# Decay-row construction in the delta-rule front: the cumulative gate rows are built by per-chunk matmuls on the Tensor engine instead of a Vector-engine product and one wide matmul

A Trainium2 kernel in raw Bass, reviewed for correctness before it was run.

## The reference

~~~python
import math
import jax
import jax.numpy as jnp
from jax import lax
import numpy as np
D_MODEL = 1024
BATCH = 1
SEQ = 512
DEPTH = 2
DN_HEADS = 8
DN_HEAD_DIM = 128
DN_WIDTH = DN_HEADS * DN_HEAD_DIM
DN_CONV = 5
DN_CHUNK = 64
SW_HEADS = 16
SW_KV_HEADS = 4
SW_HEAD_DIM = 64
SW_WINDOW = 128
SW_BLOCK = 128
ROPE_THETA = 10000.0
FFN_HIDDEN = ((8 * D_MODEL // 3 + 255) // 256) * 256
DN_ALPHA = (2.0 * DEPTH) ** 0.25
DN_BETA = (8.0 * DEPTH) ** -0.25
LN_EPS = 1e-5
RMS_EPS = 1e-6
COL_SIZES = (
    3 * DN_WIDTH,
    DN_WIDTH,
    2 * DN_HEADS,
    2 * DN_HEADS,
    SW_HEADS * SW_HEAD_DIM,
    SW_KV_HEADS * SW_HEAD_DIM,
    SW_KV_HEADS * SW_HEAD_DIM,
    2 * D_MODEL,
)
IN_COLS = sum(COL_SIZES)
kernel_name = "hybrid_deltanet_swa_deepnorm_encoder"
def layer_norm(x, g, b):
    xf = x.astype(jnp.float32)
    mu = jnp.mean(xf, axis=-1, keepdims=True)
    var = jnp.mean(jnp.square(xf - mu), axis=-1, keepdims=True)
    y = (xf - mu) * lax.rsqrt(var + LN_EPS) * g.astype(jnp.float32) + b.astype(jnp.float32)
    return y.astype(x.dtype)
def l2_normalize(x):
    xf = x.astype(jnp.float32)
    return xf * lax.rsqrt(jnp.sum(xf * xf, axis=-1, keepdims=True) + RMS_EPS)
def depthwise_conv_centred(x, w):
    c = x.shape[-1]
    half = DN_CONV // 2
    return lax.conv_general_dilated(
        x, w[:, None, :].astype(x.dtype), window_strides=(1,),
        padding=[(half, half)], dimension_numbers=("NWC", "WIO", "NWC"),
        feature_group_count=c)
def rope_tables(seq_len):
    half = SW_HEAD_DIM // 2
    inv_freq = ROPE_THETA ** (-jnp.arange(half, dtype=jnp.float32) / half)
    pos = jnp.arange(seq_len, dtype=jnp.float32)
    ang = pos[:, None] * inv_freq[None, :]
    return jnp.cos(ang), jnp.sin(ang)
def apply_rope(x, cos, sin):
    x1, x2 = jnp.split(x, 2, axis=-1)
    c = cos[None, :, None, :].astype(x.dtype)
    s = sin[None, :, None, :].astype(x.dtype)
    return jnp.concatenate([x1 * c - x2 * s, x2 * c + x1 * s], axis=-1)
def chunk_gated_delta_rule(q, k, v, g, beta):
    b_, t_, h_, dk = q.shape
    dv = v.shape[-1]
    n_chunks = t_ // DN_CHUNK
    f32 = jnp.float32
    def chunks(a):
        a = a.astype(f32).reshape((b_, n_chunks, DN_CHUNK, h_) + a.shape[3:])
        return jnp.moveaxis(a, 3, 1)
    q, k, v, beta = chunks(q), chunks(k), chunks(v), chunks(beta)
    g = jnp.cumsum(chunks(g), axis=-1)
    idx = jnp.arange(DN_CHUNK)
    lower_incl = idx[:, None] >= idx[None, :]
    strict = idx[:, None] > idx[None, :]
    decay = jnp.exp(jnp.where(lower_incl, g[..., :, None] - g[..., None, :], -jnp.inf))
    kk = jnp.einsum("bhnid,bhnjd->bhnij", k, k)
    eye = jnp.eye(DN_CHUNK, dtype=f32)
    lmat = jnp.where(strict, beta[..., :, None] * kk * decay, 0.0) + eye
    t_inv = lax.linalg.triangular_solve(
        lmat, jnp.broadcast_to(eye, lmat.shape), left_side=True, lower=True,
        unit_diagonal=True)
    u = jnp.einsum("bhnij,bhnjd->bhnid", t_inv, v * beta[..., None])
    w = jnp.einsum("bhnij,bhnjd->bhnid", t_inv, k * (beta * jnp.exp(g))[..., None])
    qk = jnp.einsum("bhnid,bhnjd->bhnij", q, k) * decay
    q_dec = q * jnp.exp(g)[..., None]
    g_last = g[..., -1]
    k_dec = k * jnp.exp(g_last[..., None] - g)[..., None]
    xs = tuple(jnp.moveaxis(a, 2, 0) for a in (u, w, qk, q_dec, k_dec, g_last))
    def step(state, inp):
        u_n, w_n, qk_n, qd_n, kd_n, gl_n = inp
        v_new = u_n - jnp.einsum("bhcd,bhde->bhce", w_n, state)
        o_n = (jnp.einsum("bhcd,bhde->bhce", qd_n, state)
               + jnp.einsum("bhij,bhje->bhie", qk_n, v_new))
        state = (state * jnp.exp(gl_n)[..., None, None]
                 + jnp.einsum("bhcd,bhce->bhde", kd_n, v_new))
        return state, o_n
    s0 = jnp.zeros((b_, h_, dk, dv), f32)
    _, o = lax.scan(step, s0, xs)
    return jnp.transpose(o, (1, 0, 3, 2, 4)).reshape(b_, t_, h_, dv)
def windowed_gqa_sink(q, k, v, sinks):
    b_, t_, hq, d = q.shape
    hkv = k.shape[2]
    grp = hq // hkv
    nb = t_ // SW_BLOCK
    pad = ((0, 0), (SW_BLOCK, SW_BLOCK), (0, 0), (0, 0))
    def bands(a):
        ab = jnp.pad(a, pad).reshape(b_, nb + 2, SW_BLOCK, hkv, d)
        return jnp.concatenate([ab[:, :-2], ab[:, 1:-1], ab[:, 2:]], axis=2)
    kb, vb = bands(k), bands(v)
    qb = q.reshape(b_, nb, SW_BLOCK, hkv, grp, d)
    s = jnp.einsum("bnqhgd,bnkhd->bnhgqk", qb, kb).astype(jnp.float32) * (d ** -0.5)
    blk = jnp.arange(nb)[:, None, None] * SW_BLOCK
    qpos = blk + jnp.arange(SW_BLOCK)[None, :, None]
    kpos = blk - SW_BLOCK + jnp.arange(3 * SW_BLOCK)[None, None, :]
    valid = (jnp.abs(qpos - kpos) <= SW_WINDOW) & (kpos >= 0) & (kpos < t_)
    s = jnp.where(valid[None, :, None, None], s, -jnp.inf)
    sink = jnp.broadcast_to(
        sinks.astype(jnp.float32).reshape(hkv, grp)[None, None, :, :, None, None],
        s.shape[:-1] + (1,))
    p = jax.nn.softmax(jnp.concatenate([s, sink], axis=-1), axis=-1)[..., :-1]
    o = jnp.einsum("bnhgqk,bnkhd->bnqhgd", p.astype(v.dtype), vb)
    return o.reshape(b_, t_, hq * d)
def token_mixing(x, w_in, conv_w, a_log, dt_bias, dn_norm_w, sinks,
                 w_branch_a, w_branch_b, w_out, cos, sin):
    b_, t_, _ = x.shape
    proj = jnp.einsum("btd,de->bte", x, w_in)
    offs = [sum(COL_SIZES[:i + 1]) for i in range(len(COL_SIZES) - 1)]
    qkv_dn, z, b_dn, a_dn, q_sw, k_sw, v_sw, gates = jnp.split(proj, offs, axis=-1)
    qkv_dn = jax.nn.silu(depthwise_conv_centred(qkv_dn, conv_w))
    q_dn, k_dn, v_dn = [a.reshape(b_, t_, DN_HEADS, DN_HEAD_DIM)
                        for a in jnp.split(qkv_dn, 3, axis=-1)]
    q_dn = l2_normalize(q_dn) * (DN_HEAD_DIM ** -0.5)
    k_dn = l2_normalize(k_dn)
    beta = jax.nn.sigmoid(b_dn.astype(jnp.float32)).reshape(b_, t_, 2, DN_HEADS)
    g = -jnp.exp(a_log.astype(jnp.float32)) * jax.nn.softplus(
        a_dn.astype(jnp.float32).reshape(b_, t_, 2, DN_HEADS) + dt_bias.astype(jnp.float32))
    o_fwd = chunk_gated_delta_rule(q_dn, k_dn, v_dn, g[:, :, 0], beta[:, :, 0])
    flip = lambda a: jnp.flip(a, axis=1)
    o_bwd = flip(chunk_gated_delta_rule(flip(q_dn), flip(k_dn), flip(v_dn),
                                        flip(g[:, :, 1]), flip(beta[:, :, 1])))
    o_dn = o_fwd + o_bwd
    o_dn = (o_dn * lax.rsqrt(jnp.mean(o_dn * o_dn, axis=-1, keepdims=True) + RMS_EPS)
            * dn_norm_w.astype(jnp.float32)
            * jax.nn.silu(z.astype(jnp.float32)).reshape(b_, t_, DN_HEADS, DN_HEAD_DIM))
    o_dn = o_dn.reshape(b_, t_, DN_WIDTH).astype(x.dtype)
    q_sw = apply_rope(q_sw.reshape(b_, t_, SW_HEADS, SW_HEAD_DIM), cos, sin)
    k_sw = apply_rope(k_sw.reshape(b_, t_, SW_KV_HEADS, SW_HEAD_DIM), cos, sin)
    v_sw = v_sw.reshape(b_, t_, SW_KV_HEADS, SW_HEAD_DIM)
    o_sw = windowed_gqa_sink(q_sw, k_sw, v_sw, sinks)
    gate_a, gate_b = jnp.split(jax.nn.sigmoid(gates), 2, axis=-1)
    merged = (gate_a * jnp.einsum("bte,ed->btd", o_dn, w_branch_a)
              + gate_b * jnp.einsum("bte,ed->btd", o_sw, w_branch_b))
    return jnp.einsum("btd,de->bte", merged, w_out)
def swiglu_ffn(x, w_gate_up, w_down):
    gu = jnp.einsum("btd,df->btf", x, w_gate_up)
    gate, up = jnp.split(gu, 2, axis=-1)
    return jnp.einsum("btf,fd->btd", jax.nn.silu(gate) * up, w_down)
def setup_inputs(seed: int = 0) -> dict:
    key = jax.random.key(seed)
    ks = jax.random.split(key, 20)
    f32 = jnp.float32
    nrm = lambda k, shape, scale: jax.random.normal(k, shape, f32) * scale
    x = jax.random.normal(ks[0], (BATCH, SEQ, D_MODEL), f32)
    w_in = nrm(ks[1], (DEPTH, D_MODEL, IN_COLS), D_MODEL ** -0.5)
    conv_w = nrm(ks[2], (DEPTH, DN_CONV, 3 * DN_WIDTH), DN_CONV ** -0.5)
    a_log = jnp.log(jax.random.uniform(ks[3], (DEPTH, 2, DN_HEADS), f32, 1.0, 16.0))
    dt = jnp.exp(jax.random.uniform(ks[4], (DEPTH, 2, DN_HEADS), f32,
                                    math.log(1e-3), math.log(1e-1)))
    dt_bias = dt + jnp.log(-jnp.expm1(-dt))
    dn_norm_w = 1.0 + nrm(ks[5], (DEPTH, DN_HEAD_DIM), 0.02)
    sinks = nrm(ks[6], (DEPTH, SW_HEADS), 0.5)
    w_branch_a = nrm(ks[7], (DEPTH, DN_WIDTH, D_MODEL), DN_WIDTH ** -0.5)
    w_branch_b = nrm(ks[8], (DEPTH, SW_HEADS * SW_HEAD_DIM, D_MODEL),
                     (SW_HEADS * SW_HEAD_DIM) ** -0.5)
    w_out = nrm(ks[9], (DEPTH, D_MODEL, D_MODEL), D_MODEL ** -0.5 * DN_BETA)
    ln1_g = 1.0 + nrm(ks[10], (DEPTH, D_MODEL), 0.02)
    ln1_b = nrm(ks[11], (DEPTH, D_MODEL), 0.02)
    w_gate_up = nrm(ks[12], (DEPTH, D_MODEL, 2 * FFN_HIDDEN), D_MODEL ** -0.5)
    w_down = nrm(ks[13], (DEPTH, FFN_HIDDEN, D_MODEL), FFN_HIDDEN ** -0.5 * DN_BETA)
    ln2_g = 1.0 + nrm(ks[14], (DEPTH, D_MODEL), 0.02)
    ln2_b = nrm(ks[15], (DEPTH, D_MODEL), 0.02)
    return {"x": x, "w_in": w_in, "conv_w": conv_w, "a_log": a_log,
            "dt_bias": dt_bias, "dn_norm_w": dn_norm_w, "sinks": sinks,
            "w_branch_a": w_branch_a, "w_branch_b": w_branch_b, "w_out": w_out,
            "ln1_g": ln1_g, "ln1_b": ln1_b, "w_gate_up": w_gate_up,
            "w_down": w_down, "ln2_g": ln2_g, "ln2_b": ln2_b}
def reference(x, w_in, conv_w, a_log, dt_bias, dn_norm_w, sinks, w_branch_a,
              w_branch_b, w_out, ln1_g, ln1_b, w_gate_up, w_down, ln2_g, ln2_b):
    cos, sin = rope_tables(x.shape[1])
    for l in range(DEPTH):
        mix = token_mixing(x, w_in[l], conv_w[l], a_log[l], dt_bias[l], dn_norm_w[l],
                           sinks[l], w_branch_a[l], w_branch_b[l], w_out[l], cos, sin)
        x = layer_norm(DN_ALPHA * x + mix, ln1_g[l], ln1_b[l])
        x = layer_norm(DN_ALPHA * x + swiglu_ffn(x, w_gate_up[l], w_down[l]), ln2_g[l], ln2_b[l])
    return x
_drawn_inputs = setup_inputs
def setup_inputs(seed=0):
    import zlib
    import numpy as np
    out = dict(_drawn_inputs(seed))
    spreads = {}
    factors = {'dn_norm_w': 8.0, 'sinks': 8.0}
    for name, (base, spread) in spreads.items():
        noise = np.random.default_rng([zlib.crc32(name.encode()), seed]).standard_normal(out[name].shape)
        drawn = base * np.exp(spread * noise) if base else spread * noise
        out[name] = jnp.asarray(drawn.astype(out[name].dtype))
    for name, factor in factors.items():
        out[name] = (out[name] * factor).astype(out[name].dtype)
    return out
~~~

## The kernel before

This version passed the check below.

Parts that the change does not touch are left out, as marked.

~~~python
from contextlib import ExitStack
import numpy as np
import concourse.bass as bass
from concourse import mybir
F32 = mybir.dt.float32
F32R = mybir.dt.float32r
BF16 = mybir.dt.bfloat16
F16 = mybir.dt.float16
I32 = mybir.dt.int32
ALU = mybir.AluOpType
ACT = mybir.ActivationFunctionType
AX_X = mybir.AxisListType.X
P = 128
SEQ = 512
D = 1024
DEPTH = 2
CHUNKS = SEQ // P
KT = D // P
HEADS = 8
CONV = 5
MID = CONV // 2
GROUPS = 4
HD = 64
GQ = 4
SWC = 1536
FF = 2816
FT = FF // P
ALPHA = (2.0 * DEPTH) ** 0.25
LN_EPS = 1e-5
RMS_EPS = 1e-6
ATT_SCALE = HD ** -0.5
NEG_BIG = 1.0e30
E_SCALE = 1024.0
LEVELS = (1, 2, 4, 8, 16, 32, 64)
U_QKV = 3 * HEADS
U_DELTA = 2 * HEADS
U_SW = SWC // 512 * (KT // 2)
U_ATT = HEADS
U_MERGE = 2 * KT
U_OUT = KT
U_GU = 2 * FT
U_DOWN = FT
UNITS = U_QKV + U_DELTA + U_SW + U_ATT + U_MERGE + U_OUT + U_GU + U_DOWN
PAIRS = UNITS // 2
SLOTS = 3
AT_QKV = 0
AT_DELTA = AT_QKV + U_QKV // 2
AT_SW = AT_DELTA + U_DELTA // 2
AT_ATT = AT_SW + U_SW // 2
AT_MERGE = AT_ATT + U_ATT // 2
AT_OUT = AT_MERGE + U_MERGE // 2
AT_GU = AT_OUT + U_OUT // 2
AT_DOWN = AT_GU + U_GU // 2
C_ID = 0
C_TRIF = P
C_TRIB = 2 * P
C_ONES = 3 * P
C_LOW = 4 * P
C_UP = C_LOW + len(LEVELS) * P
C_COS = C_UP + len(LEVELS) * P
C_SIN = C_COS + CHUNKS * HD // 2
C_ALL = C_SIN + CHUNKS * HD // 2
T_G, T_NEG_CUM, T_EG, T_NEG_EG, T_BETA, T_NEG_BETA = range(6)
BARRIERS = 4
LN_STEPS = 36
LN_SUMMED = (1, 6, 13, 20)
LN_VARIANCE = (5, 12, 19, 24)
LN_NORMED = (10, 17, 26, 28)
SMALL = 8
def trunk(nc, x_in, stream, w_ba, conv_w, a_log, dt_bias, dn_norm, sinks, ln_rows, ln_cols, consts, out):
    with ExitStack() as ctx:
# ... lines 72 to 78 left out
        def sem(name):
            return ctx.enter_context(nc.semaphore(name))
        PS = ctx.enter_context(nc.psum_tensor("PS", [P, 8, 512], F32))
# ... lines 82 to 106 left out
        KB = 1024
# ... lines 108 to 126 left out
        QKT = [[head_buf(f"QKT{s}{r}", blk) for r in range(2)] for s in range(2)]
        DT = [head_buf(f"DT{r}", blk) for r in range(2)]
        YF = [head_buf(f"YF{r}", blk) for r in range(2)]
        NAh = [head_buf(f"NAh{r}", blk, F16) for r in range(2)]
        NAT, NAl, V, TMP, X, Y = ([], [], [], [], [], [])
        for r in range(2):
            at = work[0]
# ... lines 134 to 138 left out
            Y.append(head_buf(f"Y{r}", blk, F16))
            TMP.append(place(f"TMP{r}", blk, F32, at))
        S = [[head_buf(f"S{r}{odd}", [P, P]) for odd in range(2)] for r in range(2)]
        R = [head_buf(f"R{r}", [P, P]) for r in range(2)]
        VN = [head_buf(f"VN{r}", [P, P]) for r in range(2)]
        VS = [head_buf(f"VS{r}", [P, P]) for r in range(2)]
        O1 = [head_buf(f"O1{r}", [P, P]) for r in range(2)]
        OT = [head_buf(f"OT{r}", [P, P]) for r in range(2)]
        ht = [head_buf(f"ht{s}", [P, 6, 2, CHUNKS]) for s in range(2)]
        egl = [[head_buf(f"egl{s}{r}", [P, CHUNKS]) for r in range(2)] for s in range(2)]
        bdl = [[head_buf(f"bdl{s}{r}", [P, CHUNKS]) for r in range(2)] for s in range(2)]
# ... lines 150 to 180 left out
        ident = cst[:, C_ID:C_ID + P]
        ones = cst[:, C_ONES:C_ONES + P]
        tri = [cst[:, C_TRIF:C_TRIF + P], cst[:, C_TRIB:C_TRIB + P]]
        low = [cst[:, C_LOW + n * P:C_LOW + (n + 1) * P] for n in range(len(LEVELS))]
        up = [cst[:, C_UP + n * P:C_UP + (n + 1) * P] for n in range(len(LEVELS))]
        x_mask = [low, up]
        y_mask = [up, low]
        def rows(ap):
            return ap.unsqueeze(1).broadcast_to([P, CHUNKS, P])
        def cols(ap, n=P):
            return ap.unsqueeze(2).broadcast_to([P, ap.shape[1], n])
        BLOCK_LEVELS = (5, 6)
        def new_blocks(lev, upper):
# ... lines 194 to 202 left out
        gate_pre = sem("gate_pre")
        on_used = [sem(f"on_used{s}") for s in range(2)]
        stage_done = sem("stage_done")
        ready_bf = sem("ready_bf")
        x_t = sem("x_t")
        x_hi = sem("x_hi")
        x_lo = sem("x_lo")
        conv_centred = [sem(f"conv_centred{s}") for s in range(2)]
        conv_step = [sem(f"conv_step{s}") for s in range(2)]
        conv_silu = [sem(f"conv_silu{s}") for s in range(2)]
        tok_ready = [sem(f"tok_ready{s}") for s in range(2)]
        tok_stored = sem("tok_stored")
        xf_act = sem("xf_act")
        xf_dve = sem("xf_dve")
        ba_loaded = sem("ba_loaded")
        ba_hi = sem("ba_hi")
        ba_lo = sem("ba_lo")
        ba_mm = sem("ba_mm")
        baT_ready = sem("baT_ready")
        cum_mm = sem("cum_mm")
        gate_dve = sem("gate_dve")
        gate_act = sem("gate_act")
        head_cols = sem("head_cols")
        qk_normed = sem("qk_normed")
        qk_turned = sem("qk_turned")
        qT_ready = sem("qT_ready")
        kT_ready = sem("kT_ready")
        g_tri = sem("g_tri")
        g_rows = sem("g_rows")
        decay_done = sem("decay_done")
        kk_done = sem("kk_done")
        kq_done = sem("kq_done")
        beta_decay = sem("beta_decay")
        bdl_done = sem("bdl_done")
        nat_raw = sem("nat_raw")
        nat_done = sem("nat_done")
        na_hi = sem("na_hi")
        na_lo = sem("na_lo")
        e_mm = [sem(f"e_mm{r}") for r in range(2)]
        e_ready = [sem(f"e_ready{r}") for r in range(2)]
        y_fix = [sem(f"y_fix{r}") for r in range(2)]
        y_done = [sem(f"y_done{r}") for r in range(2)]
        extra_out = [sem(f"extra_out{s}") for s in range(2)]
        qkt_done = sem("qkt_done")
        na_turned = sem("na_turned")
        x_upd = [sem(f"x_upd{r}") for r in range(2)]
        y_upd = [sem(f"y_upd{r}") for r in range(2)]
        v_mm = [sem(f"v_mm{r}") for r in range(2)]
        v_ready = [sem(f"v_ready{r}") for r in range(2)]
        xv_mm = [sem(f"xv_mm{r}") for r in range(2)]
        vx_mm = [sem(f"vx_mm{r}") for r in range(2)]
        ks_mm = [sem(f"ks_mm{r}") for r in range(2)]
        r_ready = [sem(f"r_ready{r}") for r in range(2)]
        tr_mm = [sem(f"tr_mm{r}") for r in range(2)]
        o1_ready = [sem(f"o1_ready{r}") for r in range(2)]
# ... lines 258 to 353 left out
        def _(pe):
            mm = nc.tensor.matmul
            def slot_of(pair, s):
                return (pair * 2 + s) % SLOTS
# ... lines 358 to 360 left out
            def product(o, ah, al, bh, bl, first, last):
                mm(o, ah, bh, start=first, stop=False)
                mm(o, al, bh, start=False, stop=False)
                return mm(o, ah, bl, start=False, stop=last)
            def feature_unit(s, bank, bh, bl, lo_count=None):
                for k in range(KT):
# ... lines 367 to 377 left out
            def token_units(l, first_pair, npairs, bh, bl, ready, ready_count, freed, freed_count):
# ... lines 379 to 385 left out
                for i in range(npairs - 1):
                    for s in range(2):
                        w_slot = unit_ready(l * PAIRS + first_pair + i, s)
                        pe.wait_ge(ready, ready_count + i * 2 + s + 1)
                        for c in (2, 3, 0, 1):
                            if i == s == 0 and c == 0:
                                pe.wait_ge(freed, freed_count)
                            ins = rows_of(i * 2 + s, w_slot, c, i == s == 0, False)
                        ins.then_inc(unit_done, 1)
                w_slots = [unit_ready(l * PAIRS + first_pair + npairs - 1, s) for s in range(2)]
                pe.wait_ge(ready, ready_count + npairs * 2)
                for c in range(CHUNKS):
                    ins = rows_of(npairs * 2 - 2, w_slots[0], c, False, False)
                    if c == CHUNKS - 1:
                        ins.then_inc(unit_done, 1)
                    rows_of(npairs * 2 - 1, w_slots[1], c, False, True).then_inc(
                        unit_done if c == CHUNKS - 1 else y_mm, 1)
            def turn_normed(l, n):
# ... lines 404 to 413 left out
            for l in range(0, DEPTH):
# ... lines 415 to 437 left out
                for r in range(2):
                    ins = mm(PS[:, 4, r * 32:(r + 1) * 32].rearrange("p (c h) -> p c h", c=CHUNKS), tri[r],
                             sm[8][:, :, r * 8:(r + 1) * 8], start=True, stop=True)
                ins.then_inc(cum_mm, 1)
                for i in range(1, U_QKV // 2):
                    for s in range(2):
                        pe.wait_ge(conv_step[s], (l * 12 + i) * (CONV - 1))
                        qkv_unit(i, s)
                        qkv_turn(i - 1, s)
                for s in range(2):
                    qkv_turn(U_QKV // 2 - 1, s)
                stage_end(pe, l, 0)
                def extra(n, h, j):
                    s, k = divmod(j, KT)
                    w_slot = slot_of(l * PAIRS + AT_DELTA + h, s)
                    if k == 0:
                        unit_ready(l * PAIRS + AT_DELTA + h, s)
                        pe.wait_ge(extra_out[s], n + 1)
                    c = slice(k * P, (k + 1) * P)
                    ins = product(PS[:, 6 + s, :], wh[w_slot][:, c], wl[w_slot][:, c], xh[:, k, :], xl[:, k, :],
                                  k == 0, k == KT - 1)
                    if k == KT - 1:
                        ins.then_inc(unit_done, 1)
                def front_turn(m, t):
                    for b, src in ((4, qn), (5, kn[t])):
                        pe.wait_ge(qk_normed, m * 2 + b - 3)
                        for c in range(CHUNKS):
                            ins = nc.tensor.transpose(PS[:, b, c * P:(c + 1) * P], src[:, c, :], ident)
                        ins.then_inc(qk_turned, 1)
                def front_rows(m, r):
                    pe.wait_ge(qT_ready, m + 1)
                    pe.wait_ge(kT_ready, m + 1)
                    pe.wait_ge(g_tri, m * 2 + r + 1)
                    mm(PS[:, 4 + r, :], ones, TMP[r][:].rearrange("p c t -> p (c t)"), start=True, stop=False)
                    mm(PS[:, 4 + r, :].rearrange("p (c t) -> p c t", c=CHUNKS), id_bf[:], rows(neg_bf[r][:]),
                       start=False, stop=True).then_inc(g_rows, 1)
                def front_products(m, t, b):
                    pe.wait_ge(decay_done, m * 2 + b - 3)
                    src, done = (kT[t], kk_done) if b == 4 else (qT[t], kq_done)
                    for c in range(CHUNKS):
                        ins = mm(PS[:, b, c * P:(c + 1) * P], kT[t][:, c, :], src[:, c, :], start=True, stop=True)
                    ins.then_inc(done, 1)
                def front_back(m, r):
                    pe.wait_ge(nat_done if r == 0 else qkt_done, m * 2 + 2)
                    for c in range(CHUNKS):
                        ins = nc.tensor.transpose(PS[:, 4 + r, c * P:(c + 1) * P], NAT[r][:, c, :], ident)
                    ins.then_inc(na_turned, 1)
                def head(h, s, more):
                    n = l * HEADS + h
                    for lev in range(1, 7):
                        for r in range(2):
                            if lev == 1:
                                pe.wait_ge(na_hi, n * 2 + r + 1)
                            pe.wait_ge(y_upd[r], n * 7 + lev)
                            for c in range(CHUNKS):
                                ins = mm(PS[:, 3 * r, c * P:(c + 1) * P], NAh[r][:, c, :], Y[r][:, c, :],
                                         start=True, stop=True)
                            ins.then_inc(v_mm[r], 1)
                        extra(n, h, lev - 1)
                        for r in range(2):
                            if lev == 1 and r == 1:
                                pe.wait_ge(na_lo, n * 2 + 2)
                            pe.wait_ge(v_ready[r], n * 6 + lev)
                            pe.wait_ge(x_upd[r], n * 7 + lev)
                            for c in range(CHUNKS):
                                ins = mm(PS[:, 3 * r + 1, c * P:(c + 1) * P], X[r][:, c, :], V[r][:, c, :],
                                         start=True, stop=True)
                            ins.then_inc(xv_mm[r], 1)
                            alone = lev in BLOCK_LEVELS
                            if not alone:
                                mm(PS[:, 3 * r + 2, :], id_16[:], X[r][:].rearrange("p c t -> p (c t)"), start=True,
                                   stop=False, skip_group_check=True)
                            for c in range(CHUNKS):
                                ins = mm(PS[:, 3 * r + 2, c * P:(c + 1) * P], V[r][:, c, :], X[r][:, c, :],
                                         start=alone, stop=True, skip_group_check=True)
                            ins.then_inc(vx_mm[r], 1)
                    for r in range(2):
                        pe.wait_ge(y_upd[r], n * 7 + 7)
                        mm(PS[:, 3 * r, :], minus_two[:], Y[r][:].rearrange("p c t -> p (c t)"), start=True,
                           stop=False, skip_group_check=True)
                        for c in range(CHUNKS):
                            o = PS[:, 3 * r, c * P:(c + 1) * P]
                            mm(o, id_16[:], id_16[:], start=False, stop=False, skip_group_check=True)
                            mm(o, NAh[r][:, c, :], Y[r][:, c, :], start=False, stop=False, skip_group_check=True)
                            ins = mm(o, NAl[r][:, c, :], Y[r][:, c, :], start=False, stop=True,
                                     skip_group_check=True)
                        ins.then_inc(e_mm[r], 1)
                    extra(n, h, 6)
                    if more:
                        pe.wait_ge(x_upd[1], n * 7 + 7)
                        front_turn(n + 1, 1 - s)
                    extra(n, h, 7)
                    for r in range(2):
                        pe.wait_ge(e_ready[r], n + 1)
                        pe.wait_ge(x_upd[r], n * 7 + 7)
                        for c in range(CHUNKS):
                            ins = mm(PS[:, 3 * r, c * P:(c + 1) * P], X[r][:, c, :], V[r][:, c, :],
                                     start=True, stop=True)
                        ins.then_inc(y_fix[r], 1)
                    for r in range(2):
                        pe.wait_ge(y_done[r], n + 1)
                    def within_chunk(step):
                        for r in range(2):
                            c = step if r == 0 else CHUNKS - 1 - step
                            pe.wait_ge(vn_ready[r], n * 4 + step + 1)
                            if step > 0:
                                pe.wait_ge(o1_ready[r], n * 3 + step)
                            mm(PS[:, 2 + r, P:2 * P], QKT[s][r][:, c, :], VN[r][:], start=True,
                               stop=True).then_inc(o_mm[r], 1)
                    for step in range(CHUNKS):
                        chunk = (step, CHUNKS - 1 - step)
                        if step > 0:
                            for r in range(2):
                                pe.wait_ge(s_ready[r], n * 3 + step)
                                mm(PS[:, r, 0:P], kT[s][:, chunk[r], :], S[r][(step - 1) % 2][:], start=True,
                                   stop=True).then_inc(ks_mm[r], 1)
                            within_chunk(step - 1)
                        for r in range(2):
                            if step == 0:
                                right = raw[:, bass.ds(h + 2 * HEADS, 1), chunk[r], :].rearrange("p a t -> p (a t)")
                            else:
                                pe.wait_ge(r_ready[r], n * 3 + step)
                                right = R[r][:]
                            mm(PS[:, r, 2 * P:3 * P], YF[r][:, chunk[r], :], right, start=True,
                               stop=True).then_inc(tr_mm[r], 1)
                        if step == 0 or not more:
                            extra(n, h, 8 + step)
                        elif step == 1:
# ... lines 566 to 568 left out
                        if step < CHUNKS - 1:
                            for r in range(2):
                                pe.wait_ge(vs_ready[r], n * 3 + step + 1)
                                mm(PS[:, r, P:2 * P], kn[s][:, chunk[r], :], VS[r][:], start=True,
                                   stop=True).then_inc(st_mm[r], 1)
                        if step > 0:
                            for r in range(2):
                                pe.wait_ge(o_out[r], n * 4 + step)
                                mm(PS[:, 2 + r, 0:P], qT[s][:, chunk[r], :], S[r][(step - 1) % 2][:], start=True,
                                   stop=True).then_inc(qs_mm[r], 1)
                        if more and step == 0:
                            front_rows(n + 1, 0)
                        if more and step == 2:
                            front_products(n + 1, 1 - s, 5)
                    if more:
                        for j in (9, 10, 11):
                            extra(n, h, j)
                    within_chunk(CHUNKS - 1)
                    extra(n, h, 12)
                    if more:
                        front_back(n + 1, 0)
                    extra(n, h, 13)
                    if more:
                        front_back(n + 1, 1)
                    extra(n, h, 14)
# ... lines 594 to 659 left out
                def first_score(n):
# ... lines 661 to 663 left out
                    score(0)
                def group(g, more):
                    n = l * GROUPS + g
                    def extra_gate(j):
# ... lines 668 to 734 left out
        def _(act):
            A = nc.scalar.activation
# ... lines 737 to 770 left out
            for l in range(0, DEPTH):
# ... lines 772 to 816 left out
                def front_decays(m, t):
                    for r in range(2):
                        edge = P - 1 if r == 0 else 0
                        act.wait_ge(g_rows, m * 2 + r + 1)
                        A(egl[t][r][:], PS[:, 4 + r, :].rearrange("p (c t) -> p c t", c=CHUNKS)[:, :, edge], ACT.Exp)
                        for c in range(CHUNKS):
# ... lines 823 to 825 left out
                def front_high(m):
                    for r in range(2):
                        act.wait_ge(na_turned, m * 2 + r + 1)
                        copy(NAh[r][:].rearrange("p c t -> p (c t)"), PS[:, 4 + r, :]).then_inc(na_hi, 1)
                def head(h, s, more):
                    n = l * HEADS + h
                    for lev in range(1, 7):
# ... lines 833 to 847 left out
                    for step in range(CHUNKS):
                        chunk = (step, CHUNKS - 1 - step)
                        for r in range(2):
# ... lines 851 to 854 left out
                            A(VN[r][:], PS[:, r, 2 * P:3 * P], ACT.Copy,
                              scale=ht[s][:, T_BETA, r, c:c + 1]).then_inc(vn_ready[r], 1)
                            if step < CHUNKS - 1:
                                A(VS[r][:], PS[:, r, 2 * P:3 * P], ACT.Copy,
                                  scale=bdl[s][r][:, c:c + 1]).then_inc(vs_ready[r], 1)
                        if step > 0:
                            for r in range(2):
                                c = chunk[r]
                                act.wait_ge(qs_mm[r], n * 3 + step)
                                A(O1[r][:], PS[:, 2 + r, 0:P], ACT.Copy,
                                  scale=ht[s][:, T_EG, r, c:c + 1]).then_inc(o1_ready[r], 1)
                        if step == 1:
                            if more:
# ... lines 868 to 916 left out
                def group_turned(n):
                    for j in range(GQ // 2):
                        act.wait_ge(qg_turned, n * 3 + j + 1)
                        copy(qgT[:, j, :], PS[:, j, :]).then_inc(qgT_act, 1)
                def group(g, more):
                    n = l * GROUPS + g
                    def gate_out(s):
# ... lines 924 to 948 left out
                for g in range(0, GROUPS - 1):
                    group(g, True)
                group(GROUPS - 1, False)
                store_hi(osw_t, l * 8, swh, osw_hi)
                stage_end(act, l, 3)
# ... lines 954 to 978 left out
        def _(dve):
            TT = nc.vector.tensor_tensor
            TS = nc.vector.tensor_scalar
            STT = nc.vector.scalar_tensor_tensor
# ... lines 983 to 992 left out
            for r in range(2):
                TS(neg_bf[r][:], tri[r], 1.0, NEG_BIG, ALU.subtract, ALU.mult).then_inc(ready_bf, 1)
            nc.vector.memset(ln_rs[:], 0.0).then_inc(ready_bf, 1)
            dve.sem_inc(sw_dve, 1)
# ... lines 997 to 1004 left out
            for l in range(0, DEPTH):
# ... lines 1006 to 1010 left out
                link(nc.vector.tensor_copy(ba[:].rearrange("p c n -> p (c n)"), PS[:, 5, 0:128]), 1)
                bias = dtb[:, bass.ds(l * 16, 16)].unsqueeze(1).broadcast_to([P, CHUNKS, 16])
                ea = exp_a[:, bass.ds(l * 16, 16)].unsqueeze(1).broadcast_to([P, CHUNKS, 16])
                link(TT(sm[0][:], ba[:, :, 16:32], bias, ALU.add), 2)
                link(TS(sm[1][:], sm[0][:], -1.0, None, ALU.mult), 3)
# ... lines 1016 to 1027 left out
                for r in range(2):
                    ins = TS(tab[:, :, T_G, r, :].rearrange("p h c -> p c h"), sm[8][:, :, r * 8:(r + 1) * 8], -1.0,
                             None, ALU.mult)
                link(ins, 11)
# ... lines 1032 to 1048 left out
                    n = l * 12 + i
                    for s in range(2):
                        tile = l * U_QKV + i * 2 + s
                        dve.wait_ge(conv_centred[s], n + 1)
                        for step, tap in enumerate((0, 1, 3, 4)):
                            d = tap - MID
                            lo, hi = max(0, -d), SEQ - max(0, d)
                            w = cw[:, bass.ds(tile, 1), tap:tap + 1].rearrange("p a b -> p (a b)")
                            if step > 0:
                                dve.wait_ge(conv_step[s], n * (CONV - 1) + step)
                            STT(conv_acc[s][:, lo:hi], PS[:, s, lo + d:hi + d], w, conv_acc[s][:, lo:hi], ALU.mult,
                                ALU.add).then_inc(conv_step[s], 1)
                dve.wait_ge(tok_stored, l * U_QKV + 2 * HEADS + 1)
                link(TS(rn[:], rn[:], RMS_EPS, None, ALU.add), 17)
                dve.wait_ge(gate_act, l * 5 + 5)
                link(nc.vector.reciprocal(rn[:], rn[:]), 18)
                link(TS(rn[:, 0:HEADS, :], rn[:, 0:HEADS, :], float(P) ** -0.5, None, ALU.mult), 19)
                stage_end(dve, l, 0)
                def bank(b):
                    return PS[:, b, :].rearrange("p (c t) -> p c t", c=CHUNKS)
                def front_scale(h, m, t):
                    nc.vector.tensor_copy(ht[t][:].rearrange("p k r c -> p (k r c)"),
                                          tab[:, bass.ds(h, 1)].rearrange("p a k r c -> p (a k r c)")).then_inc(head_cols, 1)
                    for u, dst in ((0, qn), (HEADS, kn[t])):
                        src = raw[:, bass.ds(h + u, 1), :, :].rearrange("p a c t -> p (a c) t")
                        TT(dst[:], src, cols(rn[:, bass.ds(h + u, 1), :].rearrange("p a c -> p (a c)")),
                           ALU.mult).then_inc(qk_normed, 1)
                def front_tri(m, t):
                    dve.wait_ge(head_cols, m + 1)
                    for r in range(2):
                        TT(TMP[r][:], rows(tri[r]), cols(ht[t][:, T_G, r, :]), ALU.mult).then_inc(g_tri, 1)
                def front_nat(m, t, r):
                    dve.wait_ge(decay_done, m * 2 + r + 1)
                    TT(TMP[r][:], DT[r][:], cols(ht[t][:, T_NEG_BETA, r, :]), ALU.mult).then_inc(beta_decay, 1)
                    dve.wait_ge(beta_decay, m * 2 + r + 1)
                    dve.wait_ge(kk_done, m + 1)
                    TT(NAT[r][:], TMP[r][:], bank(4), ALU.mult).then_inc(nat_raw, 1)
                    dve.wait_ge(nat_raw, m * 2 + r + 1)
                    settle(dve)
                    nc.vector.copy_predicated(NAT[r][:], rows(ident.bitcast(I32)), rows(ident)).then_inc(nat_done, 1)
                def front_qk(m, t, r):
                    dve.wait_ge(kq_done, m + 1)
                    TT(QKT[t][r][:], DT[r][:], bank(5), ALU.mult).then_inc(qkt_done, 1)
                def front_start(m, t):
                    for r in range(2):
                        dve.wait_ge(nat_done, m * 2 + r + 1)
                        TT(Y[r][:], NAT[r][:], rows(y_mask[r][0]), ALU.mult).then_inc(y_upd[r], 1)
                    for r in range(2):
                        dve.wait_ge(na_hi, m * 2 + r + 1)
                        TT(X[r][:], NAh[r][:], rows(x_mask[r][0]), ALU.mult).then_inc(x_upd[r], 1)
                    for r in range(2):
                        edge = P - 1 if r == 0 else 0
                        TT(bdl[t][r][:], DT[r][:, :, edge], ht[t][:, T_BETA, r, :], ALU.mult).then_inc(bdl_done, 1)
                def head(h, s, more):
                    n = l * HEADS + h
                    def value(c):
                        return raw[:, bass.ds(h + 2 * HEADS, 1), c, :].rearrange("p a t -> p (a t)")
                    def output(step):
# ... lines 1107 to 1124 left out
                    for lev in range(1, 7):
                        for r in range(2):
                            dve.wait_ge(v_mm[r], n * 6 + lev)
                            if lev == 1:
                                dve.wait_ge(y_upd[r], n * 7 + 1)
                            TT(V[r][:], bank(3 * r), rows(y_mask[r][lev]), ALU.mult).then_inc(v_ready[r], 1)
                        if lev == 1:
                            for r in range(2):
                                dve.wait_ge(na_hi, n * 2 + r + 1)
                                TT(NAl[r][:], bank(4 + r), NAh[r][:], ALU.subtract).then_inc(na_lo, 1)
                        for r in range(2):
                            dve.wait_ge(xv_mm[r], n * 6 + lev)
                            if lev in BLOCK_LEVELS:
                                for a, b in new_blocks(lev, r == 0):
                                    ins = nc.vector.tensor_copy(Y[r][a, :, b], bank(3 * r + 1)[a, :, b])
                                ins.then_inc(y_upd[r], 1)
                            else:
                                TT(Y[r][:], bank(3 * r + 1), Y[r][:], ALU.add).then_inc(y_upd[r], 1)
                    if more:
                        front_scale(h + 1, n + 1, 1 - s)
                    for r in range(2):
                        dve.wait_ge(y_fix[r], n + 1)
                        STT(YF[r][:], bank(3 * r), 1.0 / E_SCALE, Y[r][:], ALU.mult, ALU.add).then_inc(y_done[r], 1)
                    for step in range(CHUNKS):
                        for r in range(2):
                            c = step if r == 0 else CHUNKS - 1 - step
                            if step > 0:
                                dve.wait_ge(ks_mm[r], n * 3 + step)
                                STT(R[r][:], PS[:, r, 0:P], ht[s][:, T_NEG_EG, r, c:c + 1], value(c), ALU.mult,
                                    ALU.add).then_inc(r_ready[r], 1)
                        if step > 0:
                            output(step - 1)
                        if more and step == 0:
                            for r in range(2):
                                dve.wait_ge(y_done[r], n + 1)
                            front_tri(n + 1, 1 - s)
                        if more and step >= 2:
                            if step == 3:
                                front_qk(n + 1, 1 - s, 0)
                            front_nat(n + 1, 1 - s, step - 2)
                        if step < CHUNKS - 1:
                            for r in range(2):
                                c = step if r == 0 else CHUNKS - 1 - step
                                dve.wait_ge(st_mm[r], n * 3 + step + 1)
                                if step == 0:
                                    nc.vector.tensor_copy(S[r][0][:], PS[:, r, P:2 * P]).then_inc(s_ready[r], 1)
                                else:
                                    dve.wait_ge(s_ready[r], n * 3 + step)
                                    STT(S[r][step % 2][:], S[r][(step - 1) % 2][:], egl[s][r][:, c:c + 1],
                                        PS[:, r, P:2 * P], ALU.mult,
                                        ALU.add).then_inc(s_ready[r], 1)
                    output(CHUNKS - 1)
                    if more:
                        front_qk(n + 1, 1 - s, 1)
                        front_start(n + 1, 1 - s)
                front_scale(0, l * HEADS, 0)
                front_tri(l * HEADS, 0)
                front_nat(l * HEADS, 0, 0)
                front_nat(l * HEADS, 0, 1)
                for r in range(2):
                    front_qk(l * HEADS, 0, r)
                front_start(l * HEADS, 0)
                for i in range(0, HEADS // 2 - 1):
                    head(i * 2, 0, True)
                    head(i * 2 + 1, 1, True)
                head(HEADS - 2, 0, True)
                head(HEADS - 1, 1, False)
                stage_end(dve, l, 1)
                dve.wait_ge(o_ss, (l + 1) * HEADS)
                TS(rno[:], rno[:], 1.0 / P, RMS_EPS, ALU.mult, ALU.add).then_inc(rno_dve, 1)
                dve.wait_ge(rno_act, l + 1)
                nc.vector.reciprocal(rno[:], rno[:]).then_inc(rno_dve, 1)
                dve.wait_ge(rno_dve, l * 3 + 2)
                dve.sem_inc(rno_dve, 1)
                def gated_output(i, s):
                    n = l * 4 + i
                    src = o_dn[:, bass.ds(i * 2 + s, 1), :, :].rearrange("p a c t -> p (a c) t")
                    dve.wait_ge(on_used[s], n + 1)
                    TT(on[s][:], src, cols(rno[:, bass.ds(i * 2 + s, 1), :].rearrange("p a c -> p (a c)")),
                       ALU.mult).then_inc(on_ready[s], 1)
                    dve.wait_ge(on_turned[s], n + 1)
                    dve.wait_ge(z_silu[s], n + 1)
                    dve.sem_inc(on_used[s], 1)
                    STT(oz[s][:], PS[:, 4 + s, :], dn_w[:, bass.ds(l, 1)], zs[s][:], ALU.mult,
# ... lines 1209 to 1214 left out
                for b in range(0, 2):
# ... lines 1216 to 1218 left out
                    for c in (2, 3):
                        nc.vector.tensor_copy(o_sw[:, c, bass.ds(b * 512, 512)], PS[:, c, :]).then_inc(sw_dve, 1)
                cos2 = cst[:, C_COS:C_COS + CHUNKS * 32].rearrange("p (c k) -> p c k", c=CHUNKS).unsqueeze(2).broadcast_to([P, CHUNKS, 2, 32])
                sin2 = cst[:, C_SIN:C_SIN + CHUNKS * 32].rearrange("p (c k) -> p c k", c=CHUNKS).unsqueeze(2).broadcast_to([P, CHUNKS, 2, 32])
                def rotate(src, dst, s, m):
                    src, dst = (t.rearrange("p c (q k) -> p c q k", q=2) for t in (src, dst))
# ... lines 1225 to 1243 left out
                def group_turned(n):
                    dve.wait_ge(qg_turned, n * 3 + 3)
                    for j in range(2):
                        part = slice(j * HD, (j + 1) * HD)
                        nc.vector.tensor_copy(kgT[part, j, :], PS[part, 2, :]).then_inc(qgT_dve, 1)
                def group(g, more):
                    n = l * GROUPS + g
                    snk_g = snk[:, bass.ds(l * 16 + g * GQ, GQ)]
# ... lines 1252 to 1262 left out
                    for b in range(CHUNKS):
# ... lines 1264 to 1275 left out
                        ins.then_inc(pT_dve, 1)
                        if b == CHUNKS - 1 and more:
                            group_turned(n + 1)
                        dve.wait_ge(den_step, m * 2)
                        dve.wait_ge(pv_mm, m)
                        TT(o_sw[:, b, bass.ds(g * GQ * HD, GQ * HD)].rearrange("p (q k) -> p q k", q=GQ),
                           PS[:, 7, 0:GQ * HD].rearrange("p (q k) -> p q k", q=GQ), cols(rd[:], HD),
                           ALU.mult).then_inc(o_scaled, 1)
                for j in range(2):
# ... lines 1285 to 1287 left out
                for g in range(0, GROUPS - 1):
                    group(g, True)
                group(GROUPS - 1, False)
                store_lo(osw_hi, l * 8, swh, swl, osw_lo)
                stage_end(dve, l, 3)
# ... lines 1293 to 1403 left out
def kernel(x, w_in, conv_w, a_log, dt_bias, dn_norm_w, sinks, w_branch_a, w_branch_b, w_out,
# ... lines 1405 to 1442 left out
    args = [nc.dram_tensor(k, v.shape, mybir.dt.from_np(v.dtype), kind="ExternalInput").ap() for k, v in arrays.items()]
    out = nc.dram_tensor("out", (P, CHUNKS, D), F32, kind="ExternalOutput").ap()
# ... lines 1445 to 1448 left out
~~~

## The change

The front of each delta-rule head needs the cumulative gate broadcast over all partitions, plus a triangular mask, in banks 4 and 5. Instead of having VectorE form `TMP = tri * g` and multiplying it by `ones`, the new code feeds the gate column itself, broadcast along the free dimension, as the stationary operand against `tri[r]`, one matmul per chunk. This removes `front_tri`, its semaphore `g_tri` and two large VectorE products per head. PE then depends only on `head_cols` and the q/k evacuations.

~~~diff
--- before.py
+++ after.py
@@ -226,9 +226,8 @@
         qk_normed = sem("qk_normed")
         qk_turned = sem("qk_turned")
         qT_ready = sem("qT_ready")
         kT_ready = sem("kT_ready")
-        g_tri = sem("g_tri")
         g_rows = sem("g_rows")
         decay_done = sem("decay_done")
         kk_done = sem("kk_done")
         kq_done = sem("kq_done")
@@ -466,12 +465,14 @@
                         ins.then_inc(qk_turned, 1)
                 def front_rows(m, r):
                     pe.wait_ge(qT_ready, m + 1)
                     pe.wait_ge(kT_ready, m + 1)
-                    pe.wait_ge(g_tri, m * 2 + r + 1)
-                    mm(PS[:, 4 + r, :], ones, TMP[r][:].rearrange("p c t -> p (c t)"), start=True, stop=False)
+                    pe.wait_ge(head_cols, m + 1)
+                    for c in range(CHUNKS):
+                        mm(PS[:, 4 + r, c * P:(c + 1) * P], ht[m % 2][:, T_G, r, c:c + 1].broadcast_to([P, P]), tri[r],
+                           start=True, stop=False, skip_group_check=True)
                     mm(PS[:, 4 + r, :].rearrange("p (c t) -> p c t", c=CHUNKS), id_bf[:], rows(neg_bf[r][:]),
-                       start=False, stop=True).then_inc(g_rows, 1)
+                       start=False, stop=True, skip_group_check=True).then_inc(g_rows, 1)
                 def front_products(m, t, b):
                     pe.wait_ge(decay_done, m * 2 + b - 3)
                     src, done = (kT[t], kk_done) if b == 4 else (qT[t], kq_done)
                     for c in range(CHUNKS):
@@ -1072,12 +1073,8 @@
                     for u, dst in ((0, qn), (HEADS, kn[t])):
                         src = raw[:, bass.ds(h + u, 1), :, :].rearrange("p a c t -> p (a c) t")
                         TT(dst[:], src, cols(rn[:, bass.ds(h + u, 1), :].rearrange("p a c -> p (a c)")),
                            ALU.mult).then_inc(qk_normed, 1)
-                def front_tri(m, t):
-                    dve.wait_ge(head_cols, m + 1)
-                    for r in range(2):
-                        TT(TMP[r][:], rows(tri[r]), cols(ht[t][:, T_G, r, :]), ALU.mult).then_inc(g_tri, 1)
                 def front_nat(m, t, r):
                     dve.wait_ge(decay_done, m * 2 + r + 1)
                     TT(TMP[r][:], DT[r][:], cols(ht[t][:, T_NEG_BETA, r, :]), ALU.mult).then_inc(beta_decay, 1)
                     dve.wait_ge(beta_decay, m * 2 + r + 1)
@@ -1153,12 +1150,8 @@
                                 STT(R[r][:], PS[:, r, 0:P], ht[s][:, T_NEG_EG, r, c:c + 1], value(c), ALU.mult,
                                     ALU.add).then_inc(r_ready[r], 1)
                         if step > 0:
                             output(step - 1)
-                        if more and step == 0:
-                            for r in range(2):
-                                dve.wait_ge(y_done[r], n + 1)
-                            front_tri(n + 1, 1 - s)
                         if more and step >= 2:
                             if step == 3:
                                 front_qk(n + 1, 1 - s, 0)
                             front_nat(n + 1, 1 - s, step - 2)
@@ -1177,9 +1170,8 @@
                     if more:
                         front_qk(n + 1, 1 - s, 1)
                         front_start(n + 1, 1 - s)
                 front_scale(0, l * HEADS, 0)
-                front_tri(l * HEADS, 0)
                 front_nat(l * HEADS, 0, 0)
                 front_nat(l * HEADS, 0, 1)
                 for r in range(2):
                     front_qk(l * HEADS, 0, r)
~~~

## The check

The check is the build for the chip, then a run in the instruction-level simulator with its race detector on. The run must end, and the outputs must be finite and agree with the reference within bounds. The ways it can end:

A. it passes
B. a data race: two accesses to the same memory (SBUF, PSUM or DRAM) that nothing orders, a PSUM bank conflict among them
C. a semaphore race: a wait that different increments can meet, or an increment or clear that is not ordered with a wait and can change what the wait sees
D. deadlock or hang: instructions wait on each other for ever, whether the build finds the cycle, the simulator stops, or the run times out
E. NaN or inf turns up in an output or on the way
F. wrong values: finite, but they differ from the reference by more than the check allows
G. a read of memory that was never written or still holds another tile's data, or an access out of bounds
H. the build refuses the kernel: no space, an operand or instruction that the hardware rules do not allow, or a check of the builder such as low-precision accumulation
I. the chip stops the program with an error

## The review, before the run

**Algebra and shapes.** The stationary operand `ht[m % 2][:, T_G, r, c:c+1].broadcast_to([P, P])` gives out[i, t] = sum_p g[p]·tri[p, t]. This equals the old `ones.T @ (tri * g)`. The parity holds: m = l·8 + h, so `m % 2` equals t at every call. A stationary step of 0 looks legal, and both operands are fp32 as before.

**ht.** DVE writes it in `front_scale`, which increments `head_cols` once per head. PE waits `head_cols` ≥ m + 1, which matches over all 16 heads. DVE no longer waits on `head_cols` itself. Its reads in `front_nat` follow `decay_done`, which follows `g_rows`, which follows PE's `head_cols` wait. The next overwrite of the same slot comes two heads later, after `decay_done`. Safe.

**TMP and the removed y_done wait.** TMP shares space with other head buffers. Its first write is now in `front_nat` at step 2, or at the layer start after the barrier. That write waits `decay_done`, and PE issues `front_rows` only after `pe.wait_ge(y_done[r], n + 1)`. The `y_fix` waits cover the PE readers of X, V, Y and NAl. Safe.

**Banks 4 and 5 between engines.** PE still waits `qT_ready` and `kT_ready` before writing. ACT reads after `g_rows`, which the last matmul increments. No race or cycle appears. `g_tri` has no remaining visible wait or increment.

**PSUM written bits.** This is the place that deserves the least trust. The old code opened the bank with one 512-column `start=True` matmul, and the mask matmul then accumulated over all of it. The new code issues four `start=True, stop=False` matmuls on 128-column slices of one bank, then one whole-bank matmul with `start=False`.

The Trainium skill's PSUM page states that a starting matmul clears the written bits of the whole 2 KiB bank in the quadrants it touches, not only of its own columns. Each slice here spans all 128 partitions. After c = 3 only columns 384–511 have their bits set; c = 1, 2 and 3 have cleared those of the earlier chunks. The mask matmul therefore adds in chunk 3 and overwrites chunks 0–2. `skip_group_check=True` silences the check for overlapping groups and does not change the bits.

The existing code elsewhere opens a bank with a whole-bank start and then accumulates slices, as with `minus_two` and `id_16`. Issuing the mask first with `start=True`, then the four slices with `start=False`, would have been sound.

**Consequence.** In chunks 0–2 the bank holds 0 or −1e30, without the cumulative gate. By its name, `T_NEG_CUM` supplies the activation bias in the elided lines. Then DT becomes exp(−cum_j) instead of exp(cum_i − cum_j), and `egl` becomes 1.

The gate g is negative, so −cum_j is positive. Per step |g| is about A·dt·1.6, with A in 1–16 and dt in 0.001–0.1. Over 128 positions −cum reaches about 205·A·dt. At A = 8, dt = 0.02 that is about 33, so DT is about 1e14; stronger heads pass 88 and overflow fp32.

`front_high` copies the transposed product into `NAh`, which is F16 with a maximum of 65504. A value near e^16, times beta and a k·k product near 0.09, already exceeds that. About half of the 16 head-direction pairs in layer 0 reach this range. `TT(X[r][:], NAh[r][:], rows(x_mask[r][0]), ALU.mult)` then forms inf·0 = NaN, and the inverse, the state and both layers' outputs inherit it. A merely finite error is less likely than NaN.

**Chances.** A 0.14, B 0.03, C 0.01, D 0.01, E 0.63, F 0.13, G 0.01, H 0.03, I 0.01.

Forecast: E

## The result

The version produced NaN or inf.

~~~text
NonfiniteError: NAh1_117 has 4195 nonfinite elements, 25.604248046875%
~~~

## The repair

A later version passed the same check. Against the failing version:

~~~diff
--- before.py
+++ after.py
@@ -463,19 +463,19 @@
                         for c in range(CHUNKS):
                             ins = nc.tensor.transpose(PS[:, b, c * P:(c + 1) * P], src[:, c, :], ident)
                         ins.then_inc(qk_turned, 1)
                 def front_rows(m, r):
                     pe.wait_ge(qT_ready, m + 1)
                     pe.wait_ge(kT_ready, m + 1)
                     pe.wait_ge(head_cols, m + 1)
                     for c in range(CHUNKS):
                         mm(PS[:, 4 + r, c * P:(c + 1) * P], ht[m % 2][:, T_G, r, c:c + 1].broadcast_to([P, P]), tri[r],
-                           start=True, stop=False, skip_group_check=True)
+                           start=c == 0, stop=False, skip_group_check=True)
                     mm(PS[:, 4 + r, :].rearrange("p (c t) -> p c t", c=CHUNKS), id_bf[:], rows(neg_bf[r][:]),
                        start=False, stop=True, skip_group_check=True).then_inc(g_rows, 1)
                 def front_products(m, t, b):
                     pe.wait_ge(decay_done, m * 2 + b - 3)
                     src, done = (kT[t], kk_done) if b == 4 else (qT[t], kq_done)
                     for c in range(CHUNKS):
                         ins = mm(PS[:, b, c * P:(c + 1) * P], kT[t][:, c, :], src[:, c, :], start=True, stop=True)
                     ins.then_inc(done, 1)
                 def front_back(m, r):
~~~

## Why

**The fault.** The failing version builds each decay-row bank with four narrow matmuls and one wide one. The narrow ones are `mm(PS[:, 4 + r, c * P:(c + 1) * P], ..., tri[r], start=True, stop=False, skip_group_check=True)`. The wide one adds the mask with `id_bf[:], rows(neg_bf[r][:]), start=False, stop=True`.

The Trainium skill's page "PSUM — Partial Sum Buffer" says that a starting matmul clears the written bits of the whole 2 KiB bank, in every 32-partition quadrant it writes. The data stay as they are. `PS[:, 4 + r, :]` is 512 fp32 columns, exactly one bank, and each slice covers all 128 partitions.

Bits set after each narrow matmul:

| matmul | columns with the bit set |
|---|---|
| c = 0 | 0–127 |
| c = 1 | 128–255 |
| c = 2 | 256–383 |
| c = 3 | 384–511 |

The mask matmul therefore adds only in columns 384–511. In columns 0–383 the bits are clear, so it overwrites the cumulative gate with the mask alone: 0 where `tri[r]` is 1, and about −1e30 elsewhere.

**From there to the message.** ACT exponentiates the bank into `DT`. The line with its bias is left out; the name `T_NEG_CUM` and the reference suggest the negated cumulative gate. In chunks 0–2, where the mask is 0, the exponent is then −cum of the partition instead of a difference of two cumulative sums that is at most 0. The gate is negative, so this is positive and grows along the chunk.

`front_nat` multiplies `DT` by `T_NEG_BETA` and the k·k product to give `NAT`. PE transposes `NAT`, and `front_high` copies it into `NAh`, declared `F16`. A magnitude past 65504 becomes inf there, and the tool names `NAh1`, the r = 1 buffer.

4195 elements at 25.604248046875% means a total of 16384, which is 128 × 128. That is the size of one operand `NAh[r][:, c, :]`. One strict triangle of it holds 8128 elements, so 4195 fits inside.

**The repair.** `start=c == 0` is the only line changed, and it is a cure. The first slice clears the whole bank's bits and sets those of columns 0–127. The other three find clear bits, overwrite stale data and set their own. When the mask matmul runs, every column has its bit set, so it adds everywhere. The same page gives this as a sound way for groups on disjoint columns to share a bank.

`skip_group_check=True` is in both versions. It neither caused the overwriting nor cured it. What the check would have said of the failing version without it is not run. The removal of `g_tri`, `front_tri` and the `y_done` waits on VectorE, and the broadcast stationary operand, remain in the passing version and have no part in the fault.

**Not settled.** The message does not give the layer, the head, or the instruction at which the check fired. It does not show whether the values were finite in fp32 until the F16 copy or already infinite in `DT`; that it names `NAh1` favours the first. Why r = 1 is reported rather than r = 0 is also open.

## On a chip

Yes. The PSUM page describes this clearing of a whole bank's bits as measured on trn2, and says that such a mistake gives wrong numbers with no error. The kernel would run to its end with the cumulative gate missing from three chunks of four and with values too large for F16 reaching `NAh`; this was not run on a chip.

## The review in hindsight

The review found the fault and chose the right letter. The deciding step was to follow the written bits through the four starts: "After c = 3 only columns 384–511 have their bits set". It then did not stop at "wrong values". It carried the missing term to the sign of the exponent and to the narrowest dtype downstream, `NAh` in F16 with a maximum of 65504, and that separated E from F. The run named that very buffer.

Two details went further than the evidence. The review placed the NaN at inf·0 in `TT(X[r][:], NAh[r][:], rows(x_mask[r][0]), ALU.mult)`, while the message reports non-finite elements in `NAh1` itself and says nothing of `X`. Its claim that about half of the head-direction pairs overflow is an estimate that the run does not confirm. Neither made the forecast wrong.

The order it proposed, the mask first with `start=True` and the slices after it, differs from the repair that passed and is not run.

## What to carry to other kernels

When one wide matmul into a PSUM bank is split into column slices and a later matmul accumulates over all of them, no slice after the first may start in the quadrants they share. List, matmul by matmul, which columns still have their written bit set before a later accumulating matmul covers them. Where `skip_group_check=True` appears, do this by hand, since it silences the check for overlapping groups and does not change the bits. Then follow a lost term to the narrowest dtype downstream: losing the term that kept an exponent at or below zero surfaced here as non-finite elements in an F16 buffer.
